# A change to a kernel

A Trainium2 kernel in Tile for eight cores. Each change is traced through the code before it is run; then its result is given, and at the end why.

## The reference

~~~python
import jax, jax.numpy as jnp
from jax import lax
import numpy as np
D_MODEL = 2048
BATCH = 1
SEQ = 256
DEPTH = 1
D_MIX = D_MODEL
ATTN_HEADS = 8
HEAD_DIM = 128
D_ATTN = ATTN_HEADS * HEAD_DIM
SGU_GROUPS = 8
SGU_GROUP_DIM = (D_MIX - D_ATTN) // SGU_GROUPS
D_SGU = SGU_GROUPS * SGU_GROUP_DIM
D_IN = 3 * D_ATTN + 2 * D_SGU
MOBA_BLOCK = 256
MOBA_TOPK = 3
Q_CHUNK = 32
SGU_CHUNK = 128
D_FF = 5632
EPS = 1e-6
NEG_INF = -1e30
kernel_name = 'hymba_moba_sgu_macaron'
def rmsnorm(x, g):
    xf = x.astype(jnp.float32)
    y = xf * lax.rsqrt(jnp.mean(xf * xf, axis=-1, keepdims=True) + EPS)
    return (y * g.astype(jnp.float32)).astype(x.dtype)
def swiglu(h, w_gate, w_up, w_down):
    return (jax.nn.silu(h @ w_gate) * (h @ w_up)) @ w_down
def pad_seq(a, axis, multiple):
    s = a.shape[axis]
    s_pad = -(-s // multiple) * multiple
    widths = [(0, 0)] * a.ndim
    widths[axis] = (0, s_pad - s)
    return jnp.pad(a, widths), s_pad
def moba_attention(q, k, v):
    B, H, S, Dh = q.shape
    q, S_pad = pad_seq(q, 2, MOBA_BLOCK)
    k, _ = pad_seq(k, 2, MOBA_BLOCK)
    v, _ = pad_seq(v, 2, MOBA_BLOCK)
    nb = S_pad // MOBA_BLOCK
    kb = k.reshape(B, H, nb, MOBA_BLOCK, Dh)
    vb = v.reshape(B, H, nb, MOBA_BLOCK, Dh)
    k_mean = jnp.mean(kb.astype(jnp.float32), axis=3)
    q_blk = jnp.arange(S_pad) // MOBA_BLOCK
    gate = jnp.einsum('bhsd,bhnd->bhsn', q.astype(jnp.float32), k_mean)
    fully_past = jnp.arange(nb)[None, :] < q_blk[:, None]
    gate = jnp.where(fully_past, gate, NEG_INF)
    topk = min(MOBA_TOPK, nb)
    _, sel_idx = lax.top_k(gate, topk)
    sel_valid = jnp.arange(topk)[None, :] < q_blk[:, None]
    gather = jax.vmap(jax.vmap(lambda blocks, ids: blocks[ids]))
    scale = HEAD_DIM ** -0.5
    def chunk(c):
        start = c * Q_CHUNK
        q_c = lax.dynamic_slice_in_dim(q, start, Q_CHUNK, axis=2)
        idx_c = lax.dynamic_slice_in_dim(sel_idx, start, Q_CHUNK, axis=2)
        valid_c = lax.dynamic_slice_in_dim(sel_valid, start, Q_CHUNK, axis=0)
        own = start // MOBA_BLOCK
        k_own = lax.dynamic_index_in_dim(kb, own, axis=2, keepdims=False)
        v_own = lax.dynamic_index_in_dim(vb, own, axis=2, keepdims=False)
        q_pos = start + jnp.arange(Q_CHUNK)
        k_pos = own * MOBA_BLOCK + jnp.arange(MOBA_BLOCK)
        s_own = jnp.einsum('bhqd,bhkd->bhqk', q_c, k_own).astype(jnp.float32) * scale
        s_own = jnp.where(k_pos[None, :] <= q_pos[:, None], s_own, NEG_INF)
        k_sel = gather(kb, idx_c)
        v_sel = gather(vb, idx_c)
        s_sel = jnp.einsum('bhqd,bhqjkd->bhqjk', q_c, k_sel).astype(jnp.float32) * scale
        s_sel = jnp.where(valid_c[:, :, None], s_sel, NEG_INF)
        s_all = jnp.concatenate(
            [s_own, s_sel.reshape(B, H, Q_CHUNK, topk * MOBA_BLOCK)], axis=-1)
        p = jax.nn.softmax(s_all, axis=-1).astype(v.dtype)
        p_own = p[..., :MOBA_BLOCK]
        p_sel = p[..., MOBA_BLOCK:].reshape(B, H, Q_CHUNK, topk, MOBA_BLOCK)
        return (jnp.einsum('bhqk,bhkd->bhqd', p_own, v_own)
                + jnp.einsum('bhqjk,bhqjkd->bhqd', p_sel, v_sel))
    out = lax.map(chunk, jnp.arange(S_pad // Q_CHUNK))
    out = out.transpose(1, 2, 0, 3, 4).reshape(B, H, S_pad, Dh)
    return out[:, :, :S]
def spatial_gating(z, ln_g, ln_b, w_s, b_s):
    B, S, _ = z.shape
    u, g = jnp.split(z, 2, axis=-1)
    g = g.reshape(B, S, SGU_GROUPS, SGU_GROUP_DIM)
    gf = g.astype(jnp.float32)
    mu = jnp.mean(gf, axis=-1, keepdims=True)
    var = jnp.mean(jnp.square(gf - mu), axis=-1, keepdims=True)
    gf = (gf - mu) * lax.rsqrt(var + EPS)
    g = (gf * ln_g.reshape(SGU_GROUPS, SGU_GROUP_DIM)
         + ln_b.reshape(SGU_GROUPS, SGU_GROUP_DIM)).astype(z.dtype)
    g, S_pad = pad_seq(g, 1, SGU_CHUNK)
    gc = g.reshape(B, S_pad // SGU_CHUNK, SGU_CHUNK, SGU_GROUPS, SGU_GROUP_DIM)
    w = jnp.tril(w_s)
    mixed = jnp.einsum('gts,bnsgc->bntgc', w, gc) + b_s.T[None, None, :, :, None]
    mixed = mixed.reshape(B, S_pad, D_SGU)[:, :S]
    return u * mixed
def setup_float32(seed: int = 0) -> dict:
    key = jax.random.key(0)
    ks = jax.random.split(key, 20)
    n = lambda k, shape, s: jax.random.normal(k, shape, jnp.float32) * s
    gain = lambda k, shape: 1.0 + 0.05 * jax.random.normal(k, shape, jnp.float32)
    L = DEPTH
    return {
        'x': n(ks[0], (BATCH, SEQ, D_MODEL), 1.0),
        'ffn1_norm': gain(ks[1], (L, D_MODEL)),
        'ffn1_w_gate': n(ks[2], (L, D_MODEL, D_FF), D_MODEL ** -0.5),
        'ffn1_w_up': n(ks[3], (L, D_MODEL, D_FF), D_MODEL ** -0.5),
        'ffn1_w_down': n(ks[4], (L, D_FF, D_MODEL), D_FF ** -0.5),
        'mix_norm': gain(ks[5], (L, D_MODEL)),
        'w_in': n(ks[6], (L, D_MODEL, D_IN), D_MODEL ** -0.5),
        'q_norm': gain(ks[7], (L, HEAD_DIM)),
        'k_norm': gain(ks[8], (L, HEAD_DIM)),
        'sgu_ln_gain': gain(ks[9], (L, D_SGU)),
        'sgu_ln_bias': n(ks[10], (L, D_SGU), 0.02),
        'sgu_w_spatial': n(ks[11], (L, SGU_GROUPS, SGU_CHUNK, SGU_CHUNK), 0.5 * SGU_CHUNK ** -0.5),
        'sgu_b_spatial': 1.0 + 0.1 * jax.random.normal(ks[12], (L, SGU_GROUPS, SGU_CHUNK), jnp.float32),
        'attn_out_gain': gain(ks[13], (L, D_ATTN)),
        'sgu_out_gain': gain(ks[14], (L, D_SGU)),
        'w_out': n(ks[15], (L, D_MIX, D_MODEL), D_MIX ** -0.5),
        'ffn2_norm': gain(ks[16], (L, D_MODEL)),
        'ffn2_w_gate': n(ks[17], (L, D_MODEL, D_FF), D_MODEL ** -0.5),
        'ffn2_w_up': n(ks[18], (L, D_MODEL, D_FF), D_MODEL ** -0.5),
        'ffn2_w_down': n(ks[19], (L, D_FF, D_MODEL), D_FF ** -0.5),
    }
def reference_float32(x, ffn1_norm, ffn1_w_gate, ffn1_w_up, ffn1_w_down, mix_norm, w_in,
              q_norm, k_norm, sgu_ln_gain, sgu_ln_bias, sgu_w_spatial, sgu_b_spatial,
              attn_out_gain, sgu_out_gain, w_out, ffn2_norm, ffn2_w_gate, ffn2_w_up,
              ffn2_w_down):
    B, S, _ = x.shape
    for l in range(DEPTH):
        h = rmsnorm(x, ffn1_norm[l])
        x = x + 0.5 * swiglu(h, ffn1_w_gate[l], ffn1_w_up[l], ffn1_w_down[l])
        h = rmsnorm(x, mix_norm[l])
        proj = h @ w_in[l]
        q = proj[..., :D_ATTN]
        k = proj[..., D_ATTN:2 * D_ATTN]
        v = proj[..., 2 * D_ATTN:3 * D_ATTN]
        z = proj[..., 3 * D_ATTN:]
        to_heads = lambda t: t.reshape(B, S, ATTN_HEADS, HEAD_DIM).transpose(0, 2, 1, 3)
        q = rmsnorm(to_heads(q), q_norm[l])
        k = rmsnorm(to_heads(k), k_norm[l])
        v = to_heads(v)
        attn = moba_attention(q, k, v).transpose(0, 2, 1, 3).reshape(B, S, D_ATTN)
        sgu = spatial_gating(jax.nn.gelu(z), sgu_ln_gain[l], sgu_ln_bias[l],
                             sgu_w_spatial[l], sgu_b_spatial[l])
        mixed = jnp.concatenate(
            [rmsnorm(attn, attn_out_gain[l]), rmsnorm(sgu, sgu_out_gain[l])], axis=-1)
        x = x + mixed @ w_out[l]
        h = rmsnorm(x, ffn2_norm[l])
        x = x + 0.5 * swiglu(h, ffn2_w_gate[l], ffn2_w_up[l], ffn2_w_down[l])
    return x
_drawn_inputs = setup_float32
def setup_float32(seed=0):
    import zlib
    import numpy as np
    out = dict(_drawn_inputs(seed))
    spreads = {}
    factors = {'sgu_ln_gain': 7.062, 'sgu_ln_bias': 34.419, 'ffn2_norm': 3.972}
    for name, (base, spread) in spreads.items():
        noise = np.random.default_rng([zlib.crc32(name.encode()), seed]).standard_normal(out[name].shape)
        drawn = base * np.exp(spread * noise) if base else spread * noise
        out[name] = __import__('jax').numpy.asarray(drawn.astype(out[name].dtype))
    for name, factor in factors.items():
        out[name] = (out[name] * factor).astype(out[name].dtype)
    return out
def setup_inputs():
    return {k: jnp.asarray(v).astype(jnp.bfloat16) for k, v in setup_float32(0).items()}
def reference(**inputs):
    out = reference_float32(**{k: v.astype(jnp.float32) for k, v in inputs.items()})
    return jax.tree.map(lambda v: v.astype(jnp.bfloat16), out)
~~~

## The kernel

This version passes the check below.

~~~python
import contextlib
from concourse import bass, mybir
F32 = mybir.dt.float32
BF16 = mybir.dt.bfloat16
ACT = mybir.ActivationFunctionType
ALU = mybir.AluOpType
AX = mybir.AxisListType
SH = ("core_a", "core_b", "hbm")
EPS = 1e-6
NEG = -1e30
D = 2048
FS = 704
CH = ((0, 256), (256, 512), (512, 704))
DEPTH = 5
def input_shard_spec():
    col = (None, None, SH)
    row = (None, SH, None)
    return {
        "ffn1_w_gate": col, "ffn1_w_up": col, "ffn1_w_down": row,
        "ffn2_w_gate": col, "ffn2_w_up": col, "ffn2_w_down": row,
        "sgu_ln_gain": (None, SH), "sgu_ln_bias": (None, SH),
        "sgu_w_spatial": (None, SH, None, None), "sgu_b_spatial": (None, SH, None),
        "attn_out_gain": (None, SH), "sgu_out_gain": (None, SH),
    }
def kernel(tc, ins, outs):
    nc = tc.nc
    out = outs[0]
    groups = [list(range(8))]
    v, s, g, t = nc.vector, nc.scalar, nc.gpsimd, nc.tensor
    with contextlib.ExitStack() as st:
        pool = st.enter_context(tc.sbuf_pool(name="const", bufs=1))
        wp = st.enter_context(tc.sbuf_pool(name="weights", bufs=1))
        work = st.enter_context(tc.sbuf_pool(name="work", bufs=2))
        sm = st.enter_context(tc.sbuf_pool(name="small", bufs=2))
        pb = st.enter_context(tc.psum_pool(name="pb", bufs=1))
        def bank(tag, shape=(128, 512)):
            return pb.tile(list(shape), F32, name=f"bk{tag}", tag=tag)
        ntb = [0]
        def tbank(tag=None):
            ntb[0] += 1
            return pb.tile([128, 4, 128], BF16, name="tb", tag=tag or ("T" if ntb[0] % 2 else "X"))
        E = mybir.EngineType
        st.enter_context(tc.manual_schedule(engines={E.PE, E.SP, E.Activation, E.DVE, E.Pool}))
        ident = pool.tile([128, 128], BF16, name="ident")
        v.memset(ident[:], 1.0)
        g.affine_select(out=ident[:], in_=ident[:], pattern=[[-1, 128]], compare_op=ALU.is_equal, fill=0.0, base=0, channel_multiplier=1)
        one = pool.tile([128, 512], BF16, name="one")
        v.memset(one[:], 1.0)
        mhalf = pool.tile([128, 2], F32, name="mhalf")
        v.memset(mhalf[:], -0.5)
        xs = [[pool.tile([128, 512], BF16, name=f"xs{h}{c}") for c in range(4)] for h in range(2)]
        xv = ins["x"][0].rearrange("(h p) (c f) -> p h c f", p=128, f=512)
        vec1 = pool.tile([16, 128], BF16, name="vec1")
        s.dma_start(out=vec1[:], in_=ins["ffn1_norm"][0].rearrange("(k p) -> k p", p=128))
        s.dma_start(out=xs[1][0][:], in_=xv[:, 1, 0])
        loads, hold = [], []
        def data_dep(d, on):
            tc.add_manual_dep(d.ins, on.ins.name,
                              mybir.DependencyInfo(mybir.DependencyClass.Sync, mybir.DependencyReason.DATA),
                              reason="load order")
        def ld(out_, in_, depth=DEPTH):
            d = nc.sync.dma_start(out=out_, in_=in_)
            while hold:
                data_dep(d, hold.pop())
            if len(loads) >= depth:
                data_dep(d, loads[-depth])
            loads.append(d)
        gu = [wp.tile([128, 2, FS], BF16, name=f"gu{k}") for k in range(16)]
        dn = [wp.tile([128, D], BF16, name=f"dn{k}") for k in range(6)]
        def load_gu(n, k):
            for j, u in enumerate(("gate", "up")):
                yield ld(gu[k][:, j], ins[f"{n}_w_{u}"][0, k * 128:(k + 1) * 128, :], 4 if n == "ffn2" and k < 3 else DEPTH)
        def load_dn(n, k, c):
            r = 128 if k < 5 else 64
            ld(dn[k][0:r, c * 1024:(c + 1) * 1024], ins[f"{n}_w_down"][0, k * 128:k * 128 + r, c * 1024:(c + 1) * 1024], 4)
        def load_ffn2():
            for k in range(16):
                yield from load_gu("ffn2", k)
            for c in range(2):
                for k in range(6):
                    yield load_dn("ffn2", k, c)
        ld(xs[0][0][:], xv[:, 0, 0])
        for k in range(16):
            list(load_gu("ffn1", k))
            if k in (1, 4, 8):
                for h in range(2):
                    ld(xs[h][(k + 2) // 3][:], xv[:, h, (k + 2) // 3])
        for k in range(6):
            for c in range(2):
                load_dn("ffn1", k, c)
        pid = nc.sync.partition_id()
        w1 = [wp.tile([128, 3, 4, 128], BF16, name=f"w1{k}") for k in range(4)]
        w2 = [wp.tile([128, 2, 4, 128], BF16, name=f"w2{k}") for k in range(4)]
        wiv = ins["w_in"][0].rearrange("(k p) (j c) -> p j k c", p=128, j=5)
        for k in range(4):
            for i, j in ((0, 0), (1, 1), (2, 4)):
                ld(w1[k][:, i], wiv[:, j, 4 * k:4 * k + 4, bass.ds(pid * 128, 128)], 4)
        for k in range(4):
            for i, j in ((0, 2), (1, 3)):
                ld(w2[k][:, i], wiv[:, j, 4 * k:4 * k + 4, bass.ds(pid * 128, 128)], 4)
        wo = [wp.tile([128, 4, 256], BF16, name=f"wo{i}") for i in range(4)]
        wov = ins["w_out"][0].rearrange("(k p) (j c) -> p j k c", p=128, j=2)
        def load_wo():
            for i in range(4):
                for j in range(2):
                    yield ld(wo[i][:, :, j * 128:(j + 1) * 128], wov[:, j, 4 * i:4 * i + 4, bass.ds(pid * 128, 128)], 4)
        aT = [[pool.tile([128, 2, 128], BF16, name=f"aT{h}{i}") for i in range(3)] for h in range(2)]
        for h in range(2):
            v.memset(aT[h][2][64:128, 1], 0.0)
        v.memset(dn[5][64:128, :], 0.0)
        mask = pool.tile([128, 256], BF16, name="mask")
        v.memset(mask[:], 0.0)
        g.affine_select(out=mask[:], in_=mask[:], pattern=[[-1, 256]], compare_op=ALU.is_ge, fill=NEG, base=128, channel_multiplier=1)
        dm = pool.tile([128, 1], F32, name="dm")
        def table(func, after):
            s.activation(out=dm[:], in_=after, func=func)
        table(ACT.Silu, mhalf[:, 0:1])
        pw = bank("X")
        for _ in range(8):
            t.matmul(pw[:], lhsT=one[:, 0:128], rhs=one[:], start=True, stop=True)
        c1 = pool.tile([128, 16], F32, name="c1")
        p = tbank()
        t.transpose(out=p[:, 0, 0:16], in_=vec1[:], identity=ident[0:16, 0:16])
        v.tensor_copy(out=c1[:], in_=p[:, 0, 0:16])
        xT = [[pool.tile([128, 4, 128], BF16, name=f"xT{h}{c}", tag=f"xT{h}{c}") for c in range(4)] for h in range(2)]
        def x_t(h, c):
            p = tbank()
            for i in range(4):
                t.transpose(out=p[:, i], in_=xs[h][c][:, i * 128:(i + 1) * 128], identity=ident[:])
            v.tensor_tensor(out=xT[h][c][:], in0=p[:], in1=c1[:, 4 * c:4 * c + 4].unsqueeze(2).broadcast_to([128, 4, 128]), op=ALU.mult)
        def rsq(out_, in_, eps=EPS):
            v.tensor_scalar(out=out_, in0=in_, scalar1=eps, scalar2=None, op0=ALU.add)
            g.tensor_tensor(out=out_, in0=out_, in1=mhalf[:, 0:out_.shape[1]], op=ALU.pow)
        rs = {}
        xms = [pool.tile([128, 4], F32, name=f"xms{h}") for h in range(2)]
        def x_sq(h, c):
            junk = work.tile([128, 512], BF16, name="junk")
            s.activation(out=junk[:], in_=xs[h][c][:], func=ACT.Square, scale=D ** -0.5, accum_out=xms[h][:, c:c + 1])
        def x_stat(h):
            ms = sm.tile([128, 1], F32, name="ms")
            v.tensor_reduce(out=ms[:], in_=xms[h][:], axis=AX.X, op=ALU.add)
            rs[h] = sm.tile([128, 1], F32, name="rs0")
            rsq(rs[h][:], ms[:])
        def xt(name, shape):
            return [pool.tile(shape, BF16, name=f"{name}{h}") for h in range(2)]
        def xt2(name, shapes):
            return [[pool.tile([128, 8, n], BF16, name=f"{name}{h}{j}") for j, n in enumerate(shapes)] for h in range(2)]
        agm = xt("agm", [128, 8, 260])
        rs1, ag1, ag2 = xt2("rs1", (128, 128)), xt2("ag1", (128, 130)), xt2("ag2", (128, 132))
        rs2, agf = ([pool.tile([128, 8, 128], BF16, name=f"{nm}{i}") for i in range(4)] for nm in ("rs2", "agf"))
        bufs = [b for l in (*rs1, *ag1, agm, *ag2, rs2, agf) for b in l]
        cc = st.enter_context(tc.collective(replica_groups=groups, shared_outs=[b[:] for b in bufs], sems=22))
        nsem = [0]
        def xch(dst, src, **kw):
            sem = cc.sems[nsem[0]]
            nsem[0] += 1
            inc = cc.remote_dma_broadcast_einops(dst, src, remote_sem=sem, **kw)
            cc.wait_inc(sem, inc, acquire=[dst])
        def a2a(dst, src):
            xch(dst[:], src[:], rearrange="R p S f -> S p R f")
        def ag(dst, src):
            xch(dst[:], src[:], repeat="R p f -> S p R f")
        def take(it, n):
            last = None
            for _ in range(n):
                e = next(it, it)
                if e is it:
                    break
                last = e
            return last
        def gu_steps(h, lhs, banks):
            for k in range(16):
                for (c0, c1_), b in zip(CH, banks):
                    n = c1_ - c0
                    t.matmul(b[:, 0:2 * n], lhsT=lhs(k), rhs=gu[k][:, :, c0:c1_], start=(k == 0), stop=(k == 15))
                    yield
        def act_steps(h, banks, r):
            a = work.tile([128, FS], BF16, name="a")
            act = work.tile([128, FS], BF16, name="act")
            for (c0, c1_), b in zip(CH, banks):
                n = c1_ - c0
                s.activation(out=a[:, c0:c1_], in_=b[:, 0:n], func=ACT.Silu, scale=r[:])
                v.scalar_tensor_tensor(out=act[:, c0:c1_], in0=b[:, n:2 * n], scalar=r[:], in1=a[:, c0:c1_], op0=ALU.mult, op1=ALU.mult)
                yield a, act
        def act_pre(h, banks, r):
            return take(act_steps(h, banks, r), 3)
        def act_tr(h, act, tag=None):
            for i, (c0, c1_) in enumerate(CH):
                p = tbank(tag)
                t.transpose(out=p[:, 0], in_=act[:, c0:c0 + 128], identity=ident[:])
                m = c1_ - c0 - 128
                t.transpose(out=p[0:m, 1], in_=act[:, c0 + 128:c1_], identity=ident[:])
                if i == 0:
                    s.copy(out=aT[h][0][:], in_=p[:, 0:2])
                elif i == 1:
                    v.tensor_copy(out=aT[h][1][:], in_=p[:, 0:2])
                else:
                    s.copy(out=aT[h][2][:, 0], in_=p[:, 0])
                    s.copy(out=aT[h][2][0:64, 1], in_=p[0:64, 1])
                yield
        def piece(j):
            return work.tile([128, 8, 128], BF16, name="ys", tag=f"ys{j}")
        def put(ys, n, b, eng):
            o = ys[:, 4 * (n % 2):4 * (n % 2) + 4]
            i = b[:].rearrange("p (r f) -> p r f", r=4)
            return (s.copy if eng else v.tensor_copy)(out=o, in_=i)
        def put_stat(dst, stat):
            n = stat.shape[1]
            v.tensor_copy(out=dst[:, 0:n], in_=stat)
            return v.tensor_tensor(out=dst[:, n:2 * n], in0=stat, in1=dst[:, 0:n], op=ALU.subtract)
        def gathered_rs(buf, n):
            ms = sm.tile([128, 1], F32, name="gms")
            v.tensor_reduce(out=ms[:], in_=buf[1][:, :, 128:], axis=AX.XY, op=ALU.add)
            r = sm.tile([128, 1], F32, name=n)
            rsq(r[:], ms[:])
            return r, ms
        x1 = {}
        x1s = {}
        def x1_sum(h, j, tag):
            sq = work.tile([128, 128], BF16, name=f"sq{j}")
            snd = work.tile([128, 128 + 2 * j], BF16, name=f"snd1{j}")
            b = bank(tag, (128, 128))
            for r in range(8):
                t.matmul(b[:], lhsT=rs1[h][j][:, r], rhs=ident[:], start=(r == 0), stop=False)
            t.matmul(b[:], lhsT=xo2[:, h, j * 128:(j + 1) * 128], rhs=ident[:], start=False, stop=True)
            def send():
                d = v.tensor_scalar(out=snd[:, 0:128], in0=b[:], scalar1=gm[:, j:j + 1], scalar2=None, op0=ALU.mult)
                if j == 0:
                    ag(ag1[h][0], snd)
                return d
            def square():
                s.activation(out=sq[:], in_=b[:], func=ACT.Square, scale=0.5 * D ** -0.5)
            x1s[h, j] = sq, snd
            return send, square
        def x1_send(h, tag):
            b = bank(tag, (128, 1))
            for j in range(2):
                t.matmul(b[:], lhsT=x1s[h, j][0][:], rhs=one[:, 0:1], start=(j == 0), stop=(j == 1))
            snd = x1s[h, 1][1]
            d = put_stat(snd[:, 128:130], b[:])
            ag(ag1[h][1], snd)
            return d
        def x1_keep(h, tag):
            b = bank(tag, (128, 256))
            for j in range(2):
                c = slice(j * 128, (j + 1) * 128)
                for r in range(8):
                    t.matmul(b[:, c], lhsT=ident[:], rhs=rs1[h][j][:, r], start=(r == 0), stop=False)
                    yield
                t.matmul(b[:, c], lhsT=ident[:], rhs=xo2[:, h, c], start=False, stop=True)
            x1[h] = pool.tile([128, 256], F32, name=f"x1{h}", tag=f"xT{h}0")
            s.activation(out=x1[h][:], in_=b[:], func=ACT.Copy, scale=0.5)
            yield
        kT = [pool.tile([128, 128], BF16, name=f"kT{h}") for h in range(2)]
        vv = [pool.tile([128, 2, 128], BF16, name=f"vv{h}") for h in range(2)]
        def w_in(h, w, parts):
            ps = [bank(tag, (128, n, 128)) for _, n, tag in parts]
            for k in range(16):
                l = ag1[h][k // 8][:, k % 8, 0:128]
                for p, (j, n, _) in zip(ps, parts):
                    t.matmul(p[:], lhsT=l, rhs=w[k // 4][:, j:j + n, k % 4], start=(k == 0), stop=(k == 15))
                yield ps
        CG = 0.044715
        KG = (2 / 3.141592653589793) ** 0.5
        class Mix:
            def __init__(self, h, bs, bg, bo):
                self.h, self.n = h, h + 1
                self.bs, self.bo, self.bg = bs, bo, bg
                self.snd = work.tile([128, 260], BF16, name="msnd")
                self.nst = sm.tile([128, 2], F32, name="mst")
                self.jk = work.tile([128, 128], BF16, name="jk")
            def stat(self):
                h = self.h
                self.r, ms = gathered_rs(ag1[h], "rsm")
                self.em = sm.tile([128, 2], F32, name="em")
                for i, e in enumerate((EPS, 4 * EPS)):
                    v.tensor_scalar(out=self.em[:, i:i + 1], in0=ms[:], scalar1=EPS, scalar2=e, op0=ALU.add, op1=ALU.mult)
                self.rg = sm.tile([128, 1], F32, name="rg")
                v.tensor_scalar(out=self.rg[:], in0=self.r[:], scalar1=CG * KG, scalar2=None, op0=ALU.mult)
            def mask(self):
                n = self.n
                self.ps = bank(self.bs, (128, 256))
                t.matmul(self.ps[:, 0:128 * n], lhsT=ident[:], rhs=mask[:, 256 - 128 * n:256], start=True, stop=False)
            def qk(self, p, pg):
                self.pg = pg
                fs = []
                for j, nm in ((1, "fk"), (0, "fqr")):
                    ms2 = sm.tile([128, 1], F32, name="m" + nm)
                    s.activation(out=self.jk[:], in_=p[:, j], func=ACT.Square, scale=128 ** -0.5, accum_out=ms2[:])
                    f = sm.tile([128, 1], F32, name=nm)
                    v.tensor_scalar(out=f[:], in0=ms2[:], scalar1=self.em[:, 0:1], scalar2=None, op0=ALU.add)
                    g.tensor_tensor(out=f[:], in0=f[:], in1=mhalf[:, 0:1], op=ALU.pow)
                    fs.append(f)
                self.q = work.tile([128, 128], BF16, name="q")
                self.k = work.tile([128, 128], BF16, name="k")
                s.copy(out=self.q[:], in_=p[:, 0])
                v.tensor_scalar(out=self.k[:], in0=p[:, 1], scalar1=fs[0][:], scalar2=None, op0=ALU.mult)
                self.fr = fs[1]
            def fqs(self):
                self.fq = sm.tile([128, 2], F32, name="fq")
                for i, e in enumerate((128 ** -0.5, -(128 ** -0.5))):
                    v.tensor_scalar(out=self.fq[:, i:i + 1], in0=self.fr[:], scalar1=e, scalar2=None, op0=ALU.mult)
            def tq(self):
                self.pq = tbank("T")
                t.transpose(out=self.pq[:, 0], in_=self.q[:], identity=ident[:])
                self.qT = work.tile([128, 128], BF16, name="qT")
                v.tensor_scalar(out=self.qT[:], in0=self.pq[:, 0], scalar1=gqk[:], scalar2=None, op0=ALU.mult)
            def tk(self):
                pk = tbank("X")
                t.transpose(out=pk[:, 0], in_=self.k[:], identity=ident[:])
                s.copy(out=kT[self.h][:], in_=pk[:, 0])
            def score(self):
                n, ps = self.n, self.ps
                for j in range(n):
                    t.matmul(ps[:, j * 128:(j + 1) * 128], lhsT=self.qT[:], rhs=kT[j][:], start=False, stop=(j == n - 1))
            def smax(self):
                n, ps = self.n, self.ps
                mx = sm.tile([128, 1], F32, name="mx")
                v.tensor_reduce(out=mx[:], in_=ps[:, 0:128 * n], axis=AX.X, op=ALU.max)
                self.nm = sm.tile([128, 1], F32, name="nm")
                v.tensor_tensor(out=self.nm[:], in0=mx[:], in1=self.fq[:, 1:2], op=ALU.mult)
            def sexp(self):
                n, ps = self.n, self.ps
                self.pe = work.tile([128, 256], BF16, name="pe")
                self.sx = sm.tile([128, 1], F32, name="sumx")
                s.activation(out=self.pe[:, 0:128 * n], in_=ps[:, 0:128 * n], func=ACT.Exp, scale=self.fq[:, 0:1], bias=self.nm[:], accum_out=self.sx[:])
            def norm(self):
                n, sx = self.n, self.sx
                ri = sm.tile([128, 1], F32, name="ri")
                v.reciprocal(out=ri[:], in_=sx[:])
                v.tensor_scalar(out=self.pe[:, 0:128 * n], in0=self.pe[:, 0:128 * n], scalar1=ri[:], scalar2=None, op0=ALU.mult)
            def tp(self):
                n = self.n
                pp = tbank("T")
                for j in range(n):
                    t.transpose(out=pp[:, j], in_=self.pe[:, j * 128:(j + 1) * 128], identity=ident[:])
                self.pT = work.tile([128, 2, 128], BF16, name="pT")
                v.tensor_copy(out=self.pT[:, 0:n], in_=pp[:, 0:n])
            def gelu(self, p, nm, lin=None):
                z = work.tile([128, 128], F32, name=nm)
                s.activation(out=z[:], in_=p, func=ACT.Square, scale=self.r[:])
                yield z
                v.scalar_tensor_tensor(out=z[:], in0=z[:], scalar=1 / CG, in1=p, op0=ALU.add, op1=ALU.mult)
                yield z
                s.activation(out=z[:], in_=z[:], func=ACT.Tanh, scale=self.rg[:])
                yield z
                v.scalar_tensor_tensor(out=z[:], in0=z[:], scalar=1.0, in1=p if lin is None else lin, op0=ALU.add, op1=ALU.mult)
                yield z
            def gate1(self, n):
                if n:
                    if not hasattr(self, "zg"):
                        self.zg = self.gelu(self.pg[:, 0], "zg")
                    self.z = take(self.zg, n)
            def u1(self, n):
                if not hasattr(self, "zu"):
                    self.zu = self.gelu(self.p2[:, 1], "zu", vv[self.h][:, 1])
                self.uz = take(self.zu, n)
            def gate2(self):
                z = self.z
                bs = sm.tile([128, 6], F32, name="bs")
                v.bn_stats(out=bs[:], in_=z[:])
                self.mv = sm.tile([128, 2], F32, name="mv")
                v.bn_aggr(out=self.mv[:], in_=bs[:])
                self.rl = sm.tile([128, 1], F32, name="rl")
                v.tensor_tensor(out=self.rl[:], in0=self.mv[:, 1:2], in1=self.em[:, 1:2], op=ALU.add)
                g.tensor_tensor(out=self.rl[:], in0=self.rl[:], in1=mhalf[:, 0:1], op=ALU.pow)
            def gate3(self):
                t1 = work.tile([128, 128], F32, name="t1")
                v.scalar_tensor_tensor(out=t1[:], in0=self.z[:], scalar=self.mv[:, 0:1], in1=lng[:, 0], op0=ALU.subtract, op1=ALU.mult)
                self.t1 = t1
            def gate4(self):
                self.gn = work.tile([128, 128], BF16, name="gn")
                v.tensor_scalar(out=self.gn[:], in0=self.t1[:], scalar1=self.rl[:], scalar2=None, op0=ALU.mult)
            def spatial(self):
                pm = bank(self.bg, (128, 128))
                t.matmul(pm[:], lhsT=wsT[:], rhs=lng[:, 1], start=True, stop=False)
                t.matmul(pm[:], lhsT=wsT[:], rhs=self.gn[:], start=False, stop=True)
                self.pm = pm
            def val(self):
                s.activation(out=vv[self.h][:], in_=self.p2[:], func=ACT.Copy, scale=self.r[:])
            def u(self):
                self.sg = work.tile([128, 128], BF16, name="sg")
                v.scalar_tensor_tensor(out=self.sg[:], in0=self.pm[:], scalar=hb[:], in1=self.uz[:], op0=ALU.add, op1=ALU.mult)
            def pv(self):
                n = self.n
                pt, pf = bank(self.bo[0], (128, 128)), bank(self.bo[1], (128, 128))
                for j in range(n):
                    t.matmul(pt[:], lhsT=self.pT[:, j], rhs=vv[j][:, 0], start=(j == 0), stop=(j == n - 1))
                for j in range(n):
                    t.matmul(pf[:], lhsT=vv[j][:, 0], rhs=self.pT[:, j], start=(j == 0), stop=(j == n - 1))
                s.activation(out=self.jk[:], in_=pt[:], func=ACT.Square, scale=1 / 32.0, accum_out=self.nst[:, 0:1])
                v.tensor_scalar(out=self.snd[:, 0:128], in0=pf[:], scalar1=c2[:, 6:7], scalar2=None, op0=ALU.mult)
            def fin1(self):
                self.pgt = tbank("X")
                t.transpose(out=self.pgt[:, 0], in_=self.sg[:], identity=ident[:])
                s.activation(out=self.jk[:], in_=self.sg[:], func=ACT.Square, scale=1 / 32.0, accum_out=self.nst[:, 1:2])
            def fin2(self):
                snd, pg = self.snd, self.pgt
                v.tensor_scalar(out=snd[:, 128:256], in0=pg[:, 0], scalar1=c2[:, 7:8], scalar2=None, op0=ALU.mult)
                v.tensor_copy(out=snd[:, 256:258], in_=self.nst[:])
                d = v.tensor_tensor(out=snd[:, 258:260], in0=self.nst[:], in1=snd[:, 256:258], op=ALU.subtract)
                ag(agm[self.h], snd)
                return d
        x2 = {}
        def w_stat(h):
            ms = sm.tile([128, 2], F32, name="wms")
            v.tensor_reduce(out=ms[:], in_=agm[h][:, :, 256:260].rearrange("p r (l a) -> p a r l", a=2), axis=AX.XY, op=ALU.add)
            r2 = sm.tile([128, 2], F32, name="wr")
            rsq(r2[:], ms[:])
            return r2, sm.tile([128, 2], F32, name="nst")
        def w_out(h, j, tags, st):
            c = slice(j * 128, (j + 1) * 128)
            r2, nst = st
            x2b = work.tile([128, 128], BF16, name=f"x2b{j}")
            tmp = work.tile([128, 128], F32, name=f"wtmp{j}")
            for a in range(2):
                p = bank(tags[a], (128, 128))
                for r in range(8):
                    k = a * 8 + r
                    t.matmul(p[:], lhsT=agm[h][:, r, a * 128:(a + 1) * 128], rhs=wo[k // 4][:, k % 4, c], start=(r == 0), stop=(r == 7))
                    if r < 7:
                        yield
                v.scalar_tensor_tensor(out=(x2b if a else tmp)[:], in0=p[:], scalar=r2[:, a:a + 1], in1=tmp[:] if a else x1[h][:, c], op0=ALU.mult, op1=ALU.add)
                if a == 0:
                    yield
            j2 = work.tile([128, 128], BF16, name="j2", tag="junk")
            s.activation(out=j2[:], in_=x2b[:], func=ACT.Square, scale=D ** -0.5, accum_out=nst[:, j:j + 1])
            yield x2b, tmp, p
        def x2_keep(h, j, st, w):
            if j == 0:
                x2[h] = [pool.tile([128, 128], F32, name=f"x2{h}{i}", tag=f"xT{h}{1 + i}") for i in range(2)]
            v.scalar_tensor_tensor(out=x2[h][j][:], in0=w[2][:], scalar=st[0][:, 1:2], in1=w[1][:], op0=ALU.mult, op1=ALU.add)
        def x2_send(h, j, st, w):
            snd = work.tile([128, 128 + 4 * j], BF16, name=f"snd2{j}")
            pn = tbank("T")
            t.transpose(out=pn[:, 0], in_=w[0][:], identity=ident[:])
            d = v.tensor_scalar(out=snd[:, 0:128], in0=pn[:, 0], scalar1=c2[:, 2 + j:3 + j], scalar2=None, op0=ALU.mult)
            if j:
                d = put_stat(snd[:, 128:132], st[1][:])
            ag(ag2[h][j], snd)
            return d
        def down_g(h, rhs):
            b = bank(rhs[1])
            for k in range(6):
                t.matmul(b[:], lhsT=aT[h][k // 2][:, k % 2], rhs=rhs[0](dn[k]), start=(k == 0), stop=(k == 5))
                yield b
        def down_n(h, rhs):
            return take(down_g(h, rhs), 6)
        def warm(n, tag="X"):
            b = bank(tag)
            for _ in range(n):
                t.matmul(b[:], lhsT=one[:, 0:128], rhs=one[:], start=True, stop=True)
        bA = [bank(f"A{i}") for i in range(3)]
        bB = [bank(f"B{i}") for i in range(3)]
        sA = gu_steps(0, lambda k: xT[0][k // 4][:, k % 4], bA)
        sB = gu_steps(1, lambda k: xT[1][k // 4][:, k % 4], bB)
        x_t(0, 0)
        x_t(1, 0)
        for k in range(16):
            if k in (3, 7, 11):
                for h in range(2):
                    x_t(h, k // 4 + 1)
            take(sA, 3)
            if k in (1, 5, 9, 13):
                x_sq(0, k // 4)
                x_sq(1, k // 4)
            if k == 13:
                x_stat(0)
                x_stat(1)
            take(sB, 1 + k % 2)
        vec2 = pool.tile([9, 128], BF16, name="vec2")
        gpid = g.partition_id()
        for i, nm in enumerate(("mix_norm", "ffn2_norm")):
            g.dma_start(out=vec2[2 * i:2 * i + 2], in_=ins[nm][0].rearrange("(j c) -> j c", j=2)[:, bass.ds(gpid * 128, 128)])
        for i, nm in enumerate(("q_norm", "k_norm", "attn_out_gain", "sgu_out_gain")):
            g.dma_start(out=vec2[4 + i:5 + i], in_=ins[nm][0:1, :])
        g.dma_start(out=vec2[8:9], in_=ins["sgu_b_spatial"][0, 0:1, :])
        lng = pool.tile([128, 2, 128], BF16, name="lng")
        g.dma_start(out=lng[:, 0], in_=ins["sgu_ln_gain"][0:1, :].broadcast_to([128, 128]))
        g.dma_start(out=lng[:, 1], in_=ins["sgu_ln_bias"][0:1, :].broadcast_to([128, 128]))
        wsp = pool.tile([128, 128], BF16, name="wsp")
        g.dma_start(out=wsp[:], in_=ins["sgu_w_spatial"][0, 0])
        xo = pool.tile([128, 2, 256], BF16, name="xo")
        for j in range(2):
            g.dma_start(out=xo[:, :, j * 128:(j + 1) * 128],
                        in_=ins["x"][0].rearrange("(h p) (j c) -> p h j c", p=128, j=2)[:, :, j, bass.ds(gpid * 128, 128)])
        a, act = act_pre(0, bA, rs[0])
        take(sB, 4)
        for _ in act_tr(0, act):
            take(sB, 1)
        dA = [bank(tg) for tg in ("A0", "A1", "A2", "X")]
        for k in range(6):
            for n in range(4):
                t.matmul(dA[n][:], lhsT=aT[0][k // 2][:, k % 2], rhs=dn[k][:, n * 512:(n + 1) * 512], start=(k == 0), stop=(k == 5))
            if k == 4:
                c2 = pool.tile([128, 9], F32, name="c2")
                p = tbank("T")
                t.transpose(out=p[:, 0, 0:9], in_=vec2[:], identity=ident[0:9, 0:9])
                v.tensor_copy(out=c2[:], in_=p[:, 0, 0:9])
                g.affine_select(out=wsp[:], in_=wsp[:], pattern=[[-1, 128]], compare_op=ALU.is_ge, fill=0.0, base=0, channel_multiplier=1)
                wsT = pool.tile([128, 128], BF16, name="wsT")
                t.transpose(out=p[:, 1], in_=wsp[:], identity=ident[:])
                v.tensor_scalar(out=wsT[:], in0=p[:, 1], scalar1=0.5, scalar2=None, op0=ALU.mult)
                gqk = pool.tile([128, 1], F32, name="gqk")
                v.tensor_tensor(out=gqk[:], in0=c2[:, 4:5], in1=c2[:, 5:6], op=ALU.mult)
                hb = pool.tile([128, 1], F32, name="hb")
                v.tensor_scalar(out=hb[:], in0=c2[:, 8:9], scalar1=0.5, scalar2=None, op0=ALU.mult)
                gm = pool.tile([128, 2], F32, name="gm")
                v.tensor_scalar(out=gm[:], in0=c2[:, 0:2], scalar1=0.5, scalar2=None, op0=ALU.mult)
                xo2 = pool.tile([128, 2, 256], BF16, name="xo2")
                v.tensor_scalar(out=xo2[:], in0=xo[:], scalar1=2.0, scalar2=None, op0=ALU.mult)
            if k < 5:
                take(sB, 1)
        for j in range(2):
            ys = piece(j)
            put(ys, 2 * j, dA[2 * j], 0)
            put(ys, 2 * j + 1, dA[2 * j + 1], 1)
            a2a(rs1[0][j], ys)
        take(sB, 48)
        snd, sqr = x1_sum(0, 0, "A0")
        ac = act_steps(1, bB, rs[1])
        take(ac, 1)
        snd()
        a, act = take(ac, 2)
        sqr()
        snd, sqr = x1_sum(0, 1, "A1")
        aB = act_tr(1, act)
        take(aB, 1)
        sqr()
        take(aB, 1)
        snd()
        take(aB, 1)
        x1_send(0, "A2")
        table(ACT.Exp, a[:, FS - 1:FS])
        def cols1(n):
            return lambda w: w[:, n * 512:(n + 1) * 512]
        mA, mB = Mix(0, "A0", "A1", ("A0", "A2")), Mix(1, "B0", "B1", ("B0", "B2"))
        ysB = [piece(j) for j in range(2)]
        put(ysB[0], 0, down_n(1, (cols1(0), "B0")), 0)
        put(ysB[0], 1, down_n(1, (cols1(1), "B1")), 1)
        a2a(rs1[1][0], ysB[0])
        put(ysB[1], 2, down_n(1, (cols1(2), "B2")), 0)
        mA.stat()
        pqk, pg = take(w_in(0, w1, ((0, 2, "A0"), (2, 1, "A1"))), 16)
        mA.qk(pqk, pg)
        mA.gate1(2)
        snd, sqr = x1_sum(1, 0, "B1")
        w = w_in(0, w2, ((0, 2, "A2"),))
        d3 = down_g(1, (cols1(3), "B0"))
        take(d3, 4)
        mA.tk()
        mA.tq()
        snd()
        mA.fqs()
        sqr()
        mA.mask()
        mA.gate1(1)
        b3 = take(d3, 2)
        mA.score()
        mA.smax()
        lw = load_wo()
        take(lw, 2)
        hold.append(put(ysB[1], 3, b3, 1))
        a2a(rs1[1][1], ysB[1])
        take(lw, 3)
        mA.sexp()
        mA.gate1(1)
        mA.gate2()
        mA.p2, = take(w, 16)
        mA.gate3()
        mA.norm()
        mA.u1(1)
        mA.gate4()
        list(x1_keep(0, "B2"))
        snd, sqr = x1_sum(1, 1, "X")
        mA.tp()
        mA.u1(1)
        sqr()
        mA.val()
        snd()
        mA.spatial()
        wi = w_in(1, w1, ((0, 2, "B0"), (2, 1, "B1")))
        wj = w_in(1, w2, ((0, 2, "B2"),))
        take(wi, 4)
        hold.append(x1_send(1, "T"))
        take(lw, 2)
        mA.u1(2)
        take(wi, 2)
        mA.u()
        mA.pv()
        take(wi, 2)
        take(wj, 2)
        mA.fin1()
        hold.append(mA.fin2())
        take(wj, 6)
        pqk, pg = take(wi, 8)
        take(lw, 1)
        lf = load_ffn2()
        take(lf, 6)
        mB.stat()
        mB.qk(pqk, pg)
        mB.p2, = take(wj, 8)
        st = w_stat(0)
        wa = w_out(0, 0, ("A0", "A1"), st)
        wb = w_out(0, 1, ("A2", "A0"), st)
        take(wa, 6)
        mB.gate1(2)
        mB.tk()
        mB.tq()
        mB.fqs()
        mB.mask()
        wa = take(wa, 10)
        mB.val()
        mB.gate1(1)
        take(wb, 7)
        mB.score()
        mB.gate1(1)
        hold.append(x2_send(0, 0, st, wa))
        mB.smax()
        mB.gate2()
        mB.sexp()
        wb = take(wb, 9)
        mB.u1(1)
        x2_keep(0, 0, st, wa)
        mB.gate3()
        list(x1_keep(1, "X"))
        take(lf, 1)
        hold.append(x2_send(0, 1, st, wb))
        x2_keep(0, 1, st, wb)
        mB.norm()
        mB.gate4()
        mB.tp()
        mB.u1(1)
        mB.spatial()
        take(lf, 3)
        def l2(h):
            return lambda k: ag2[h][k // 8][:, k % 8, 0:128]
        bA = [bank(f"A{i}") for i in range(3)]
        sA = gu_steps(0, l2(0), bA)
        take(sA, 3)
        mB.u1(2)
        mB.u()
        mB.pv()
        take(sA, 3)
        mB.fin1()
        hold.append(mB.fin2())
        take(lf, 6)
        table(ACT.Silu, mB.pe[:, 0:1])
        take(sA, 6)
        st = w_stat(1)
        wa = take(w_out(1, 0, ("B0", "B1"), st), 16)
        wb = w_out(1, 1, ("B2", "B0"), st)
        take(wb, 8)
        hold.append(x2_send(1, 0, st, wa))
        take(lf, 1)
        wb = take(wb, 8)
        x2_keep(1, 0, st, wa)
        take(sA, 3)
        hold.append(x2_send(1, 1, st, wb))
        x2_keep(1, 1, st, wb)
        rA, _ = gathered_rs(ag2[0], "rs2")
        rB, _ = gathered_rs(ag2[1], "rs2")
        take(lf, 99)
        bB = [bank(f"B{i}") for i in range(3)]
        sB = gu_steps(1, l2(1), bB)
        take(sA, 9)
        take(sB, 6)
        for _ in range(9):
            take(sA, 3)
            take(sB, 3)
        a, act = act_pre(0, bA, rA)
        aA = act_tr(0, act, "T")
        take(sB, 6)
        for _ in range(3):
            take(aA, 1)
            take(sB, 2)
        ov = out[0].rearrange("(h p) (j r f) -> h j p r f", h=2, j=2, r=8)
        def rs_send(i, ys):
            xch(rs2[i][:], ys[:], rearrange="R p S f -> S p R f")
        def fin_sum(i, tag):
            b = bank(tag, (128, 128))
            for r in range(8):
                t.matmul(b[:], lhsT=ident[:], rhs=rs2[i][:, r], start=(r == 0), stop=(r == 7))
            x3 = work.tile([128, 128], BF16, name="x3")
            h, j = i // 2, i % 2
            v.scalar_tensor_tensor(out=x3[:], in0=b[:], scalar=0.5, in1=x2[h][j][:], op0=ALU.mult, op1=ALU.add)
            xch(agf[i][:], x3[:], repeat="R p f -> S p R f")
            nc.sync.dma_start(out=ov[h, j], in_=agf[i][:])
        take(sB, 12)
        ys = piece(0)
        put(ys, 0, down_n(0, (cols1(0), "A0")), 0)
        put(ys, 1, down_n(0, (cols1(1), "A1")), 1)
        rs_send(0, ys)
        take(sB, 12)
        ys1 = piece(1)
        put(ys1, 2, down_n(0, (cols1(2), "A2")), 0)
        take(sB, 48)
        a, act = act_pre(1, bB, rB)
        aB = act_tr(1, act, "T")
        d = down_g(0, (cols1(3), "X"))
        take(d, 5)
        take(aB, 1)
        b = take(d, 1)
        fin_sum(0, "A0")
        take(aB, 1)
        put(ys1, 3, b, 0)
        rs_send(1, ys1)
        take(aB, 2)
        ys = piece(0)
        put(ys, 0, down_n(1, (cols1(0), "B0")), 0)
        put(ys, 1, down_n(1, (cols1(1), "B1")), 1)
        rs_send(2, ys)
        ys = piece(1)
        fin_sum(1, "A0")
        put(ys, 2, down_n(1, (cols1(2), "B2")), 0)
        fin_sum(2, "A2")
        for q, tg in ((0, "A1"), (1, "X")):
            b = bank(tg, (128, 256))
            for k in range(6):
                t.matmul(b[:], lhsT=aT[1][k // 2][:, k % 2], rhs=dn[k][:, 1536 + q * 256:1792 + q * 256], start=(k == 0), stop=(k == 5))
            o = ys[:, 4 + 2 * q:6 + 2 * q]
            i = b[:].rearrange("p (r f) -> p r f", r=2)
            (v.tensor_copy if q else s.copy)(out=o, in_=i)
        rs_send(3, ys)
        fin_sum(3, "B0")
~~~

## The check

Each version is built for the chip and then run in the instruction-level simulator with its race detector on. The run must end, and the outputs must be finite and agree with the reference within bounds. A version can fail by a data race, a semaphore race, a deadlock, NaN or inf, wrong values, a read of memory that it has not written, or a refusal by the build. The simulator fills memory that was never written with NaN and refuses most reads of bytes that still belong to an earlier tile. Tile gives a tile its slot at its first write; tiles of one tag take their slots in the order in which the code first writes them, while other ready work may be reordered; a deadlock over slots is found when the kernel is built.

## Change 1, to the kernel above

~~~diff
--- before.py
+++ after.py
@@ -413,6 +413,7 @@
             r2, nst = st
             x2b = work.tile([128, 128], BF16, name=f"x2b{j}")
             tmp = work.tile([128, 128], F32, name=f"wtmp{j}")
+            x2[h, j] = pool.tile([128, 128], F32, name=f"x2{h}{j}", tag=f"xT{h}{1 + j}")
             for a in range(2):
                 p = bank(tags[a], (128, 128))
                 for r in range(8):
@@ -420,23 +421,20 @@
                     t.matmul(p[:], lhsT=agm[h][:, r, a * 128:(a + 1) * 128], rhs=wo[k // 4][:, k % 4, c], start=(r == 0), stop=(r == 7))
                     if r < 7:
                         yield
-                v.scalar_tensor_tensor(out=(x2b if a else tmp)[:], in0=p[:], scalar=r2[:, a:a + 1], in1=tmp[:] if a else x1[h][:, c], op0=ALU.mult, op1=ALU.add)
+                v.scalar_tensor_tensor(out=(x2[h, j] if a else tmp)[:], in0=p[:], scalar=r2[:, a:a + 1], in1=tmp[:] if a else x1[h][:, c], op0=ALU.mult, op1=ALU.add)
                 if a == 0:
                     yield
+            s.copy(out=x2b[:], in_=x2[h, j][:])
             j2 = work.tile([128, 128], BF16, name="j2", tag="junk")
-            s.activation(out=j2[:], in_=x2b[:], func=ACT.Square, scale=D ** -0.5, accum_out=nst[:, j:j + 1])
-            yield x2b, tmp, p
-        def x2_keep(h, j, st, w):
-            if j == 0:
-                x2[h] = [pool.tile([128, 128], F32, name=f"x2{h}{i}", tag=f"xT{h}{1 + i}") for i in range(2)]
-            v.scalar_tensor_tensor(out=x2[h][j][:], in0=w[2][:], scalar=st[0][:, 1:2], in1=w[1][:], op0=ALU.mult, op1=ALU.add)
-        def x2_send(h, j, st, w):
+            s.activation(out=j2[:], in_=x2[h, j][:], func=ACT.Square, scale=D ** -0.5, accum_out=nst[:, j:j + 1])
+            yield x2b
+        def x2_send(h, j, st, x2b):
             snd = work.tile([128, 128 + 4 * j], BF16, name=f"snd2{j}")
             pn = tbank("T")
-            t.transpose(out=pn[:, 0], in_=w[0][:], identity=ident[:])
-            d = v.tensor_scalar(out=snd[:, 0:128], in0=pn[:, 0], scalar1=c2[:, 2 + j:3 + j], scalar2=None, op0=ALU.mult)
+            t.transpose(out=pn[:, 0], in_=x2b[:], identity=ident[:])
+            d = s.activation(out=snd[:, 0:128], in_=pn[:, 0], func=ACT.Copy, scale=c2[:, 2 + j:3 + j])
             if j:
-                d = put_stat(snd[:, 128:132], st[1][:])
+                put_stat(snd[:, 128:132], st[1][:])
             ag(ag2[h][j], snd)
             return d
         def down_g(h, rhs):
@@ -562,7 +560,7 @@
         take(lw, 2)
         hold.append(put(ysB[1], 3, b3, 1))
         a2a(rs1[1][1], ysB[1])
-        take(lw, 3)
+        take(lw, 4)
         mA.sexp()
         mA.gate1(1)
         mA.gate2()
@@ -583,7 +581,7 @@
         wj = w_in(1, w2, ((0, 2, "B2"),))
         take(wi, 4)
         hold.append(x1_send(1, "T"))
-        take(lw, 2)
+        take(lw, 1)
         mA.u1(2)
         take(wi, 2)
         mA.u()
@@ -609,55 +607,57 @@
         mB.tq()
         mB.fqs()
         mB.mask()
+        mB.gate1(1)
         wa = take(wa, 10)
-        mB.val()
         mB.gate1(1)
         take(wb, 7)
         mB.score()
-        mB.gate1(1)
         hold.append(x2_send(0, 0, st, wa))
         mB.smax()
         mB.gate2()
         mB.sexp()
+        mB.val()
         wb = take(wb, 9)
-        mB.u1(1)
-        x2_keep(0, 0, st, wa)
+        mB.u1(2)
         mB.gate3()
-        list(x1_keep(1, "X"))
+        kp = x1_keep(1, "X")
+        take(kp, 12)
+        mB.norm()
         take(lf, 1)
         hold.append(x2_send(0, 1, st, wb))
-        x2_keep(0, 1, st, wb)
-        mB.norm()
-        mB.gate4()
-        mB.tp()
-        mB.u1(1)
-        mB.spatial()
-        take(lf, 3)
+        take(kp, 5)
         def l2(h):
             return lambda k: ag2[h][k // 8][:, k % 8, 0:128]
         bA = [bank(f"A{i}") for i in range(3)]
         sA = gu_steps(0, l2(0), bA)
-        take(sA, 3)
-        mB.u1(2)
+        take(sA, 2)
+        mB.gate4()
+        mB.tp()
+        mB.u1(1)
+        take(kp, 9)
+        take(sA, 2)
+        mB.spatial()
+        take(lf, 2)
+        mB.u1(1)
+        take(sA, 2)
         mB.u()
         mB.pv()
-        take(sA, 3)
+        take(sA, 4)
         mB.fin1()
         hold.append(mB.fin2())
-        take(lf, 6)
+        take(lf, 5)
         table(ACT.Silu, mB.pe[:, 0:1])
-        take(sA, 6)
+        take(sA, 8)
         st = w_stat(1)
         wa = take(w_out(1, 0, ("B0", "B1"), st), 16)
         wb = w_out(1, 1, ("B2", "B0"), st)
         take(wb, 8)
+        take(sA, 1)
         hold.append(x2_send(1, 0, st, wa))
         take(lf, 1)
         wb = take(wb, 8)
-        x2_keep(1, 0, st, wa)
-        take(sA, 3)
+        take(sA, 4)
         hold.append(x2_send(1, 1, st, wb))
-        x2_keep(1, 1, st, wb)
         rA, _ = gathered_rs(ag2[0], "rs2")
         rB, _ = gathered_rs(ag2[1], "rs2")
         take(lf, 99)
@@ -683,7 +683,7 @@
                 t.matmul(b[:], lhsT=ident[:], rhs=rs2[i][:, r], start=(r == 0), stop=(r == 7))
             x3 = work.tile([128, 128], BF16, name="x3")
             h, j = i // 2, i % 2
-            v.scalar_tensor_tensor(out=x3[:], in0=b[:], scalar=0.5, in1=x2[h][j][:], op0=ALU.mult, op1=ALU.add)
+            v.scalar_tensor_tensor(out=x3[:], in0=b[:], scalar=0.5, in1=x2[h, j][:], op0=ALU.mult, op1=ALU.add)
             xch(agf[i][:], x3[:], repeat="R p f -> S p R f")
             nc.sync.dma_start(out=ov[h, j], in_=agf[i][:])
         take(sB, 12)
~~~

### Trace

1. The diff, in order.
   - `w_out`: `x2[h, j]` (F32, tag `xT{h}{1+j}`) is created in the generator. The a=1 combine writes it, ScalarE copies it to `x2b`, Square reads it, and the last yield is `x2b` alone.
   - `x2_keep` is removed. `x2_send` scales on ScalarE and returns that activation; `put_stat` still runs.
   - `take(lw, ...)`: 3 becomes 4, and 2 becomes 1.
   - Mix B reorder: `gate1`, `val`, `u1`, `norm`, `gate4`, `tp` and `spatial` move.
   - `x1_keep(1, "X")` is split as 12, 5 and 9.
   - `sA` takes become 2, 2, 2, 4, 8, 1, 4; `lf` takes become 1, 2, 5, 1.
   - `fin_sum` reads `x2[h, j][:]`.

2. Does `x2[h, j]` have a writer before each reader, and a free slot? The a=1 trip writes all [128,128] through `out=(x2[h, j] if a else tmp)[:]`. Copy and Square follow in the code, and `fin_sum` comes much later. Tags `xT01`, `xT02`, `xT11`, `xT12` held FFN1's `xT`, whose last reads end at `take(sB, 48)`, well before `w_out`. The key is `(h, j)` in both places. This closes.

3. Does the last yield arrive where it is kept? `w_out` yields 7+1 for a=0, then 7+1 for a=1, which is 16. `wa` takes 6+10 and `wb` 7+9; for h=1 they are 16 and 8+8. Each last take returns `x2b`, the operand of the transpose. This closes.

4. Is the new activation legal? `func=ACT.Copy, scale=c2[:, 2 + j:3 + j]` reads bf16 PSUM and writes SBUF. The Trainium skill's PSUM page lets ScalarE read any dtype at element alignment, and its ScalarE page gives scale as a per-partition pointer. `snd[:, 128:132]` is still filled by `put_stat` before `ag`. The returned `d` only gates a later load; the send takes its dependencies from `snd`. This closes.

5. `wo` loads: 2+4+1+1 = 8, all of `load_wo`, still before `w_out`.

6. Does the split of `x1_keep` leave `x1[1]` unwritten? Its yields are 8 for j=0, 8 for j=1 and 1 after the activation: 17. `take(kp, 12)` ends in j=1 at r=3, and `take(kp, 5)` gives r=4..7, then the closing matmul and the activation. `take(kp, 9)` finds it exhausted. Between the parts nothing writes bank X: `x2_send` uses T, and `norm` uses no bank. This closes.

7. Mix B. `gate1` is 2+1+1 = 4 before `gate2`. `u1` is 2+1+1 = 4 before `u`, and `val` precedes the fourth step, which reads `vv[1][:, 1]`. `score` writes B0 after `mask`; `spatial` takes B1 after all `gate1` reads; `pv` takes B0 and B2 after `sexp` and the last `u1`. `tp` takes T after both h=0 sends have read theirs. `fin1` takes X after `kp` has ended. No cycle over banks appears.

8. Banks of the new `sA`: A0 and A2 are last read by `wb`'s combines, A1 by `wa`'s. Removing `x2_keep` removes a late read of them. This closes.

9. Are FFN2 weights loaded in code order before `sA` reads them? `gu_steps` makes 3 steps per k and reads `gu[k][:, :, c0:c1_]`, gate and up together. `load_gu` yields once per half, so load 2k+1 is gate k and load 2k+2 is up k. `gu` is the same tile that FFN1 used, so a read written earlier in the code than the load takes the FFN1 bytes, and the load must follow that read.
   - First: lf = 6+1 = 7, so k=0..2 are complete. `sA` 2+2 = 4 reaches k=1, c0. Covered.
   - lf +2 = 9: k=3 is complete. `sA` +2+4 = 10, the last at index 9, k=3, c0. Covered.
   - lf +5 = 14: k=6 is complete. `sA` +8 = 18 ends k=5; +1 = 19 is index 18, k=6, c0. Covered exactly.
   - lf +1 = 15: only the gate half of k=7. `sA` +4 = 23 covers indices 19..22: k=6 c1, k=6 c2, k=7 c0, k=7 c1. The up half of k=7 is load 16.

10. Does anything issue load 16 before that `take(sA, 4)`? Between `take(lf, 1)` and it stands only `wb = take(wb, 8)`. After it come `x2_send(1, 1, st, wb)`, the two `gathered_rs` lines, and then `take(lf, 99)`. So load 16 is issued after the two reads. Check against the old code: lf was 6+1+3+6+1 = 17 and `sA` 3+3+6+3 = 15, ending at k=4, so it was covered. The new totals, 15 loads against 23 steps, need 16.

11. What do the two matmuls read? `gu[7][:, 1, 0:512]` still holds `ffn1_w_up` rows 896..1023. These are finite and fully written, so neither NaN nor unwritten memory. Their `lhsT` is `ag2[0][0][:, 7]`, already gathered by `x2_send(0, 0)`. Tile orders the load behind these reads, so no race arises; the data is simply the old layer's.

12. How large is the effect? For tokens 0..127, columns 0..511 of each core's 704 up products take one of 16 k-blocks from unrelated weights of the same scale. The relative error of those products is about sqrt(2/16), or 35 percent. They pass through silu·up and the down projection to every output column of half the tokens. `ffn2_norm` is multiplied by 3.972, so the FFN2 term is large in the output. That is far from rounding error. The gate half and chunk c2 (k=7, index 23, after `take(lf, 99)`) are right.

13. Weighing. The remaining hunks close: tile lifetimes, yield counts, banks and the ScalarE scale. Load 16 placed after steps 22 and 23 of `sA` is fixed by code order, so it is met on every schedule and every core. The forecast is a run that ends with finite outputs whose first 128 rows are wrong.

Verdict before the run: it gives wrong values (chance of passing: 3 in 100).

### Result

The version gave wrong values.

~~~text
AssertionError: relative error 2.076874e-01 > 2e-2
assert 0.2076873577112603 < 0.02
~~~

## Trying a fix

Steps 9 to 11 found it: only 15 loads precede the 23 `sA` steps, so indices 21 and 22 read FFN1 data in `gu[7][:, 1]`. The message's 0.2077 against 0.02 is the wrong output of steps 11 and 12. Load 16 must be written before `take(sA, 4)`.

~~~diff
--- before.py
+++ after.py
@@ -655,5 +655,5 @@
         take(sA, 1)
         hold.append(x2_send(1, 0, st, wa))
-        take(lf, 1)
+        take(lf, 2)
         wb = take(wb, 8)
         take(sA, 4)
~~~

Sixteen loads complete k=0..7, and 23 steps end at k=7, c1, so every FFN2 step follows both halves it reads. The `lf` takes before it still cover 4, 10 and 19 steps. Load 16 waits only for earlier loads and old FFN1 readers; the `x2_send(1, 0)` hold goes to load 15, so no cycle is seen. The `x2_send(1, 1)` hold still meets load 17. The remaining risk is a second fault hidden behind the wrong values. Chance of passing: 93 in 100.

The patched version passed the check.

The pass confirms that load 16 before `take(sA, 4)` cures the fault (not run on a chip). It moves one hold: in change 1 load 16 waited for `x2_send(1, 1, st, wb)`, which now gates load 17, so the "still" in the sentence on load 17 is wrong. By the count, `take(sA, 2)` in place of `take(sA, 4)` would do as well, since `take(sA, 9)` and the takes after it finish the 48 steps. That was not run.

## Why change 1 failed

Tile orders accesses to a tile by the order in which the code writes them: an early read is legal and keeps the old contents. Before the change, 17 loads stood ahead of only 15 `sA` steps. A chip would be given the same early reads, since the program itself names the old weights (not run).

The trace in hindsight. Step 9 decided it by counting loads against matmul steps, and step 10 confirmed that nothing issues load 16 in between; both hold. Step 12's 35 percent is for the affected up products. Spread over 512 of 704 columns and half the tokens it gives about 0.21, near the message if the FFN2 term dominates the output. The patched version keeps the ScalarE scale, the `x2[h, j]` tiles, the split `x1_keep` and the Mix reorder; its pass settles these together for the check, none of them alone, and nothing on the chip.

To carry over. When a change moves loads and consumers that are stepped by separate counters over reused weight tiles, count at each take that every load the next step reads has already been written in the code; Tile keeps an early read legal and gives it the old contents.
